# Mid-layer windowed attention: softmax normalisation moved onto the probabilities, with the reciprocal-denominator transposes and buffers removed

A Trainium2 kernel in raw Bass, reviewed for correctness before it was run.

## The reference

~~~python
import jax, jax.numpy as jnp
from jax import lax
import numpy as np
D_MODEL = 1024
BATCH = 1
SEQ = 1024
DEPTH = 2
DEC_BATCH = 8
DEC_SEQ = 16
PAST_LEN = 512
CHUNK = 64
META = 16
N_A_LAYERS = DEPTH // 2
N_B_LAYERS = DEPTH - N_A_LAYERS
A_HEADS = 4
A_DQK = D_MODEL // (2 * A_HEADS)
A_DV = D_MODEL // A_HEADS
A_QK = A_HEADS * A_DQK
A_V = A_HEADS * A_DV
A_IN = 2 * A_QK + 2 * A_V + 2 * A_HEADS
B_HEAD_DIM = 64
B_Q_HEADS = D_MODEL // B_HEAD_DIM
B_KV_HEADS = 4
B_GROUP = B_Q_HEADS // B_KV_HEADS
WINDOW = 128
WINDOW_CHUNKS = WINDOW // CHUNK
ROPE_THETA = 10000.0
D_FF = -(-8 * D_MODEL // (3 * 256)) * 256
EPS = 1e-6
F_BIAS_LO = 3.0
F_BIAS_HI = 6.0
kernel_name = 'yoco_mlstm_swa_sink_stream_step'
def rmsnorm(x, g):
    xf = x.astype(jnp.float32)
    y = xf * lax.rsqrt(jnp.mean(xf * xf, axis=-1, keepdims=True) + EPS)
    return (y * g.astype(jnp.float32)).astype(x.dtype)
def rope(x, pos):
    half = x.shape[-1] // 2
    inv = ROPE_THETA ** (-jnp.arange(half, dtype=jnp.float32) / half)
    ang = pos.astype(jnp.float32)[:, None] * inv[None, :]
    cos = jnp.cos(ang)[:, None, :]
    sin = jnp.sin(ang)[:, None, :]
    xf = x.astype(jnp.float32)
    x1, x2 = xf[..., :half], xf[..., half:]
    return jnp.concatenate([x1 * cos - x2 * sin, x2 * cos + x1 * sin], axis=-1).astype(x.dtype)
def swiglu(x, w_gu, w_dn):
    g, u = jnp.split(x @ w_gu, 2, axis=-1)
    return (jax.nn.silu(g) * u) @ w_dn
def mlstm_project(xn, w_in, b_gate):
    B, S, _ = xn.shape
    p = xn @ w_in
    q, k, v, o, gates = jnp.split(p, [A_QK, 2 * A_QK, 2 * A_QK + A_V, 2 * A_QK + 2 * A_V], axis=-1)
    heads = lambda a, d: a.reshape(B, S, A_HEADS, d).transpose(0, 2, 1, 3)
    gates = (gates.astype(jnp.float32) + b_gate.astype(jnp.float32)).transpose(0, 2, 1)
    logi = gates[:, :A_HEADS]
    logf = jax.nn.log_sigmoid(gates[:, A_HEADS:])
    return heads(q, A_DQK), heads(k, A_DQK), heads(v, A_DV), o, logi, logf
def mlstm_chunk(state, q, k, v, logi, logf):
    c, n, m = state
    L = q.shape[2]
    qf = q.astype(jnp.float32) * (A_DQK ** -0.5)
    kf = k.astype(jnp.float32)
    vf = v.astype(jnp.float32)
    b = jnp.cumsum(logf, axis=-1)
    causal = jnp.tril(jnp.ones((L, L), dtype=bool))
    dmat = jnp.where(causal, b[..., :, None] - b[..., None, :] + logi[..., None, :], -jnp.inf)
    m_inter = b + m[..., None]
    m_t = jnp.maximum(m_inter, jnp.max(dmat, axis=-1))
    w = jnp.exp(dmat - m_t[..., None])
    s_in = jnp.exp(m_inter - m_t)
    qk = jnp.einsum('bhtd,bhsd->bhts', qf, kf) * w
    num = jnp.einsum('bhts,bhse->bhte', qk, vf) + s_in[..., None] * jnp.einsum('bhtd,bhde->bhte', qf, c)
    den = jnp.sum(qk, axis=-1) + s_in * jnp.einsum('bhtd,bhd->bht', qf, n)
    h = num / jnp.maximum(jnp.abs(den), jnp.exp(-m_t))[..., None]
    m_new = m_t[..., -1]
    wl = jnp.exp(b[..., -1:] - b + logi - m_new[..., None])
    decay = jnp.exp(b[..., -1] + m - m_new)
    c_new = decay[..., None, None] * c + jnp.einsum('bhs,bhsd,bhse->bhde', wl, kf, vf)
    n_new = decay[..., None] * n + jnp.einsum('bhs,bhsd->bhd', wl, kf)
    return (c_new, n_new, m_new), h
def mlstm_scan_chunks(state, q, k, v, logi, logf):
    B, H, S = q.shape[:3]
    nc = S // CHUNK
    def to_chunks(a):
        return jnp.moveaxis(a.reshape((B, H, nc, CHUNK) + a.shape[3:]), 2, 0)
    xs = tuple(to_chunks(a) for a in (q, k, v, logi, logf))
    state, hs = lax.scan(lambda st, inp: mlstm_chunk(st, *inp), state, xs)
    return state, jnp.moveaxis(hs, 0, 2).reshape(B, H, S, A_DV)
def mlstm_out(h, o, g_head, w_out):
    B, H, S, _ = h.shape
    hn = h * lax.rsqrt(jnp.mean(h * h, axis=-1, keepdims=True) + EPS)
    hn = hn.transpose(0, 2, 1, 3).reshape(B, S, A_V) * g_head.astype(jnp.float32)
    return (jax.nn.sigmoid(o.astype(jnp.float32)) * hn).astype(o.dtype) @ w_out
def mlstm_layer_prompt(xn, w_in, b_gate, g_head, w_out):
    B = xn.shape[0]
    q, k, v, o, logi, logf = mlstm_project(xn, w_in, b_gate)
    st = (jnp.zeros((B, A_HEADS, A_DQK, A_DV), jnp.float32),
          jnp.zeros((B, A_HEADS, A_DQK), jnp.float32),
          jnp.zeros((B, A_HEADS), jnp.float32))
    st, h_meta = mlstm_chunk(st, *(a[:, :, :META] for a in (q, k, v, logi, logf)))
    st, h_real = mlstm_scan_chunks(st, *(a[:, :, META:] for a in (q, k, v, logi, logf)))
    return mlstm_out(jnp.concatenate([h_meta, h_real], axis=2), o, g_head, w_out), st
def mlstm_layer_sample(xn, st, w_in, b_gate, g_head, w_out):
    q, k, v, o, logi, logf = mlstm_project(xn, w_in, b_gate)
    st, h = mlstm_chunk(st, q, k, v, logi, logf)
    return mlstm_out(h, o, g_head, w_out), st
def shared_kv(h, g_kv, w_kv, pos):
    B, S, _ = h.shape
    kv = (rmsnorm(h, g_kv) @ w_kv).reshape(B, S, 2, B_KV_HEADS, B_HEAD_DIM)
    return rope(kv[:, :, 0], pos), kv[:, :, 1]
def sink_softmax(s_meta, s_loc, mask, sinks_r):
    s_loc = jnp.where(mask, s_loc, -jnp.inf)
    sink = jnp.broadcast_to(sinks_r, s_meta.shape[:-1] + (1,))
    p = jax.nn.softmax(jnp.concatenate([s_meta, s_loc, sink], axis=-1), axis=-1)
    return p[..., :META], p[..., META:-1]
def swa_prompt(xn, w_q, sinks, w_o, k_meta, v_meta, k_real, v_real):
    B, S, _ = xn.shape
    nc = S // CHUNK
    q = rope((xn @ w_q).reshape(B, S, B_Q_HEADS, B_HEAD_DIM), META + jnp.arange(S))
    q = q.reshape(B, nc, CHUNK, B_KV_HEADS, B_GROUP, B_HEAD_DIM)
    pad = ((0, 0), ((WINDOW_CHUNKS - 1) * CHUNK, 0), (0, 0), (0, 0))
    def band(a):
        a = jnp.pad(a, pad).reshape(B, nc + WINDOW_CHUNKS - 1, CHUNK, B_KV_HEADS, B_HEAD_DIM)
        return jnp.concatenate([a[:, i:i + nc] for i in range(WINDOW_CHUNKS)], axis=2)
    kb, vb = band(k_real), band(v_real)
    slot_chunk = jnp.arange(nc)[:, None] - (WINDOW_CHUNKS - 1) + jnp.arange(WINDOW)[None, :] // CHUNK
    mask = (slot_chunk >= 0)[:, None, :]
    scale = B_HEAD_DIM ** -0.5
    s_meta = jnp.einsum('bnqkgd,bjkd->bkgnqj', q, k_meta).astype(jnp.float32) * scale
    s_loc = jnp.einsum('bnqkgd,bnjkd->bkgnqj', q, kb).astype(jnp.float32) * scale
    sinks_r = sinks.astype(jnp.float32).reshape(1, B_KV_HEADS, B_GROUP, 1, 1, 1)
    p_meta, p_loc = sink_softmax(s_meta, s_loc, mask, sinks_r)
    out = (jnp.einsum('bkgnqj,bjkd->bnqkgd', p_meta, v_meta.astype(jnp.float32))
           + jnp.einsum('bkgnqj,bnjkd->bnqkgd', p_loc, vb.astype(jnp.float32)))
    return out.reshape(B, S, B_Q_HEADS * B_HEAD_DIM).astype(xn.dtype) @ w_o
def swa_sample(xn, w_q, sinks, w_o, k_meta, v_meta, k_loc, v_loc):
    B, T, _ = xn.shape
    q = rope((xn @ w_q).reshape(B, T, B_Q_HEADS, B_HEAD_DIM), META + PAST_LEN + jnp.arange(T))
    q = q.reshape(B, T, B_KV_HEADS, B_GROUP, B_HEAD_DIM)
    kpos = PAST_LEN - WINDOW + jnp.arange(WINDOW + T)
    qpos = PAST_LEN + jnp.arange(T)
    kc = kpos // CHUNK
    qc = qpos // CHUNK
    mask = (kpos[None, :] >= 0) & (kc[None, :] <= qc[:, None]) & (kc[None, :] > qc[:, None] - WINDOW_CHUNKS)
    scale = B_HEAD_DIM ** -0.5
    s_meta = jnp.einsum('btkgd,bjkd->bkgtj', q, k_meta).astype(jnp.float32) * scale
    s_loc = jnp.einsum('btkgd,bjkd->bkgtj', q, k_loc).astype(jnp.float32) * scale
    sinks_r = sinks.astype(jnp.float32).reshape(1, B_KV_HEADS, B_GROUP, 1, 1)
    p_meta, p_loc = sink_softmax(s_meta, s_loc, mask, sinks_r)
    out = (jnp.einsum('bkgtj,bjkd->btkgd', p_meta, v_meta.astype(jnp.float32))
           + jnp.einsum('bkgtj,bjkd->btkgd', p_loc, v_loc.astype(jnp.float32)))
    return out.reshape(B, T, B_Q_HEADS * B_HEAD_DIM).astype(xn.dtype) @ w_o
def prompt_path(x, meta_tokens, norm_mix, norm_ffn, w_gate_up, w_down, a_w_in, a_b_gate, a_g_head,
                a_w_out, g_kv, w_kv, b_w_q, b_sinks, b_w_o, g_final):
    B, S, _ = x.shape
    h = jnp.concatenate([jnp.broadcast_to(meta_tokens.astype(x.dtype)[None], (B, META, D_MODEL)), x], axis=1)
    states = []
    for l in range(DEPTH):
        if l < N_A_LAYERS:
            y, st = mlstm_layer_prompt(rmsnorm(h, norm_mix[l]), a_w_in[l], a_b_gate[l], a_g_head[l], a_w_out[l])
            states.append(st)
            h = h + y
        else:
            j = l - N_A_LAYERS
            h = h + swa_prompt(rmsnorm(h, norm_mix[l]), b_w_q[j], b_sinks[j], b_w_o[j],
                               k_meta, v_meta, k_real, v_real)
        h = h + swiglu(rmsnorm(h, norm_ffn[l]), w_gate_up[l], w_down[l])
        if l == N_A_LAYERS - 1:
            k_all, v_all = shared_kv(h, g_kv, w_kv, jnp.arange(META + S))
            k_meta, v_meta = k_all[:, :META], v_all[:, :META]
            k_real, v_real = k_all[:, META:], v_all[:, META:]
            h = h[:, META:]
    y = rmsnorm(h, g_final)
    c = jnp.stack([s[0] for s in states], axis=1)
    n = jnp.stack([s[1] for s in states], axis=1)
    m = jnp.stack([s[2] for s in states], axis=1)
    return y, c, n, m, k_meta, v_meta, k_real[:, -WINDOW:], v_real[:, -WINDOW:]
def sample_path(x, state_c, state_n, state_m, cache_meta_k, cache_meta_v, cache_win_k, cache_win_v,
                norm_mix, norm_ffn, w_gate_up, w_down, a_w_in, a_b_gate, a_g_head, a_w_out,
                g_kv, w_kv, b_w_q, b_sinks, b_w_o, g_final):
    B, T, _ = x.shape
    h = x
    states = []
    for l in range(DEPTH):
        if l < N_A_LAYERS:
            st = (state_c[:, l].astype(jnp.float32), state_n[:, l].astype(jnp.float32),
                  state_m[:, l].astype(jnp.float32))
            y, st = mlstm_layer_sample(rmsnorm(h, norm_mix[l]), st, a_w_in[l], a_b_gate[l], a_g_head[l], a_w_out[l])
            states.append(st)
            h = h + y
        else:
            j = l - N_A_LAYERS
            h = h + swa_sample(rmsnorm(h, norm_mix[l]), b_w_q[j], b_sinks[j], b_w_o[j],
                               cache_meta_k, cache_meta_v, k_loc, v_loc)
        h = h + swiglu(rmsnorm(h, norm_ffn[l]), w_gate_up[l], w_down[l])
        if l == N_A_LAYERS - 1:
            k_new, v_new = shared_kv(h, g_kv, w_kv, META + PAST_LEN + jnp.arange(T))
            k_loc = jnp.concatenate([cache_win_k.astype(k_new.dtype), k_new], axis=1)
            v_loc = jnp.concatenate([cache_win_v.astype(v_new.dtype), v_new], axis=1)
    y = rmsnorm(h, g_final)
    c = jnp.stack([s[0] for s in states], axis=1)
    n = jnp.stack([s[1] for s in states], axis=1)
    m = jnp.stack([s[2] for s in states], axis=1)
    return y, c, n, m, k_loc[:, -WINDOW:], v_loc[:, -WINDOW:]
def setup_inputs(seed: int = 0) -> dict:
    key = jax.random.key(seed)
    ks = jax.random.split(key, 32)
    nrm = lambda k, shape, s: jax.random.normal(k, shape, jnp.float32) * s
    gain = lambda k, shape: 1.0 + 0.02 * jax.random.normal(k, shape, jnp.float32)
    f_bias = jnp.linspace(F_BIAS_LO, F_BIAS_HI, A_HEADS, dtype=jnp.float32)[None, :]
    a_b_gate = jnp.concatenate([nrm(ks[20], (N_A_LAYERS, A_HEADS), 0.1),
                                f_bias + nrm(ks[21], (N_A_LAYERS, A_HEADS), 0.1)], axis=-1)
    return {
        'x_prompt': nrm(ks[0], (BATCH, SEQ, D_MODEL), 1.0),
        'x_sample': nrm(ks[1], (DEC_BATCH, DEC_SEQ, D_MODEL), 1.0),
        'state_c': nrm(ks[2], (DEC_BATCH, N_A_LAYERS, A_HEADS, A_DQK, A_DV), 0.1),
        'state_n': nrm(ks[3], (DEC_BATCH, N_A_LAYERS, A_HEADS, A_DQK), 0.5),
        'state_m': nrm(ks[4], (DEC_BATCH, N_A_LAYERS, A_HEADS), 0.5),
        'cache_meta_k': nrm(ks[5], (DEC_BATCH, META, B_KV_HEADS, B_HEAD_DIM), 1.0),
        'cache_meta_v': nrm(ks[6], (DEC_BATCH, META, B_KV_HEADS, B_HEAD_DIM), 1.0),
        'cache_win_k': nrm(ks[7], (DEC_BATCH, WINDOW, B_KV_HEADS, B_HEAD_DIM), 1.0),
        'cache_win_v': nrm(ks[8], (DEC_BATCH, WINDOW, B_KV_HEADS, B_HEAD_DIM), 1.0),
        'meta_tokens': nrm(ks[9], (META, D_MODEL), 1.0),
        'norm_mix': gain(ks[10], (DEPTH, D_MODEL)),
        'norm_ffn': gain(ks[11], (DEPTH, D_MODEL)),
        'w_gate_up': nrm(ks[12], (DEPTH, D_MODEL, 2 * D_FF), D_MODEL ** -0.5),
        'w_down': nrm(ks[13], (DEPTH, D_FF, D_MODEL), D_FF ** -0.5),
        'a_w_in': nrm(ks[14], (N_A_LAYERS, D_MODEL, A_IN), D_MODEL ** -0.5),
        'a_b_gate': a_b_gate,
        'a_g_head': gain(ks[15], (N_A_LAYERS, A_V)),
        'a_w_out': nrm(ks[16], (N_A_LAYERS, A_V, D_MODEL), A_V ** -0.5),
        'g_kv': gain(ks[17], (D_MODEL,)),
        'w_kv': nrm(ks[18], (D_MODEL, 2 * B_KV_HEADS * B_HEAD_DIM), D_MODEL ** -0.5),
        'b_w_q': nrm(ks[19], (N_B_LAYERS, D_MODEL, B_Q_HEADS * B_HEAD_DIM), D_MODEL ** -0.5),
        'b_sinks': nrm(ks[22], (N_B_LAYERS, B_Q_HEADS), 0.5),
        'b_w_o': nrm(ks[23], (N_B_LAYERS, B_Q_HEADS * B_HEAD_DIM, D_MODEL), (B_Q_HEADS * B_HEAD_DIM) ** -0.5),
        'g_final': gain(ks[24], (D_MODEL,)),
    }
def reference(x_prompt, x_sample, state_c, state_n, state_m, cache_meta_k, cache_meta_v, cache_win_k,
              cache_win_v, meta_tokens, norm_mix, norm_ffn, w_gate_up, w_down, a_w_in, a_b_gate, a_g_head,
              a_w_out, g_kv, w_kv, b_w_q, b_sinks, b_w_o, g_final):
    y_p, c_p, n_p, m_p, mk_p, mv_p, wk_p, wv_p = prompt_path(
        x_prompt, meta_tokens, norm_mix, norm_ffn, w_gate_up, w_down, a_w_in, a_b_gate, a_g_head,
        a_w_out, g_kv, w_kv, b_w_q, b_sinks, b_w_o, g_final)
    y_s, c_s, n_s, m_s, wk_s, wv_s = sample_path(
        x_sample, state_c, state_n, state_m, cache_meta_k, cache_meta_v, cache_win_k, cache_win_v,
        norm_mix, norm_ffn, w_gate_up, w_down, a_w_in, a_b_gate, a_g_head, a_w_out,
        g_kv, w_kv, b_w_q, b_sinks, b_w_o, g_final)
    return (y_p, y_s, c_p, n_p, m_p, mk_p, mv_p, wk_p, wv_p, c_s, n_s, m_s, wk_s, wv_s)
_drawn_inputs = setup_inputs
def setup_inputs(seed=0):
    import zlib
    import numpy as np
    out = dict(_drawn_inputs(seed))
    spreads = {}
    factors = {'norm_ffn': 3.058,
     'a_g_head': 4.907,
     'g_kv': 8.095,
     'b_sinks': 25.877,
     'g_final': 8.077,
     'cache_meta_k': 8.0,
     'cache_meta_v': 8.0}
    for name, (base, spread) in spreads.items():
        noise = np.random.default_rng([zlib.crc32(name.encode()), seed]).standard_normal(out[name].shape)
        drawn = base * np.exp(spread * noise) if base else spread * noise
        out[name] = __import__('jax').numpy.asarray(drawn.astype(out[name].dtype))
    for name, factor in factors.items():
        out[name] = (out[name] * factor).astype(out[name].dtype)
    return out
~~~

## The kernel before

This version passed the check below.

Parts that the change does not touch are left out, as marked.

~~~python
from contextlib import ExitStack
import numpy as np
import concourse.bass as bass
from concourse import mybir
from concourse.alu_op_type import AluOpType as ALU
F32 = mybir.dt.float32
F32R = mybir.dt.float32r
ACT = mybir.ActivationFunctionType
AX_X = mybir.AxisListType.X
ds = bass.ds
P = 128
D = 1024
KD = D // P
META, SEQ, NB, TS = 16, 1024, 8, 16
NS = NB * TS
T = META + SEQ + NS
T_S = META + SEQ
TOK_ALL = [(0, 400), (400, 384), (784, 384)]
TOK_REAL = [(META + 384 * c, 384) for c in range(3)]
HA, DQK, DV = 4, 128, 256
QSCALE = DQK ** -0.5
DFF = 2816
HD, KVH = 64, 4
CHUNK, WINDOW, PAST = 64, 128, 512
EPS = 1e-6
SCORE_SCALE = HD ** -0.5
MCH = 128
NMC = SEQ // MCH
KEPT = META + CHUNK
KW = META + WINDOW
SK = KEPT + TS
NP = SEQ // CHUNK
NSTEP = NP + 2
FIRST0, FIRST1, SPREAD1 = 16, 37, 25
OG_LOAD = {33: 0, 34: 1, 37: 2}
OG_SPLIT = {34: 0, 35: 1, 40: 2}
PM, VW, XT, PV, RD, XV = 3072, 3200, 3328, 3456, 3712, 3968
# ... lines 38 to 41 left out
def _build(nc, a, ctx, upto):
# ... lines 43 to 52 left out
    def sem(name):
        phase[0].append(nc.alloc_semaphore(name))
        return phase[0][-1]
    def run(step, *args, **kw):
        phase[0] = []
        step(*args, **kw)
        nc.clear_and_free_semaphores(phase[0])
        nc.all_engine_barrier()
    def dram(name, shape):
        return nc.dram_tensor(name, shape, F32, kind="Internal").ap()
# ... lines 63 to 79 left out
    psum = ctx.enter_context(nc.psum_tensor("psum", [P, 8, 512], F32))
# ... lines 81 to 85 left out
    S = dict(locals())
# ... lines 87 to 89 left out
class Ffn:
# ... lines 91 to 144 left out
    def weight_hi(self, act, p):
        r = self.raw_of(p)
        act.wait_ge(self.w_loaded[r], self.z["w_loaded"][r] + 16 * (p // 2 + 1))
        act.activation(self.s["wh"][:, self.slot(p), :], self.s["raw"][:, r, :], ACT.Copy).then_inc(self.w_hi, 1)
    def weight_lo(self, pool, p):
        raw, wh, wl = self.s["raw"], self.s["wh"], self.s["wl"]
# ... lines 151 to 194 left out
    def scalar(self, act, x_free, h_ready):
# ... lines 196 to 208 left out
        def hidden_hi(n2):
            for c, (t0, nt) in enumerate(tok):
                act.wait_ge(self.hid, self.z["hid"] + 3 * n2 + c + 1)
                act.activation(self.hidh[:, n2 % 2, t0:t0 + nt], self.up[:, n2 % 2, t0:t0 + nt], ACT.Copy)\
                    .then_inc(self.hid_hi, 1)
        if not self.early:
# ... lines 215 to 434 left out
class Mid:
    def __init__(self, nc, a, s, f):
        self.nc, self.a, self.s, self.f = nc, a, s, f
        at, sem = s["at"], s["sem"]
        self.h, self.xh, self.xl, self.raw, self.wh, self.wl = (s[x] for x in ("h", "xh", "xl", "raw", "wh", "wl"))
        self.psum, self.ident, self.gains, self.rstd = (s[x] for x in ("psum", "ident", "gains", "rstd"))
        self.flat = self.psum[:].rearrange("p b n -> p (b n)")
        self.og_d = s["og_d"]
        self.kvq_d = s["dram"]("kvq_d", (6, P, T))
        self.groups = [(0, 0), (0, 1), (1, 0), (1, 1), (0, 2), (1, 2)] + [(n, c) for n in range(2, 12) for c in range(3)]
        self.NPROJ = len(self.groups)
        for half in range(2):
            for block in range(2):
                self.groups += [(12 + 4 * half + 2 * block + j // 2, c, j) for c in range(3) for j in range(4)]
        self.NG = len(self.groups)
        self.NP_W = 20
        self.last = [max(g for g, x in enumerate(self.groups) if x[0] == p) for p in range(self.NP_W)]
        self.wslot = [0, 1, 2] + [(p - 3) % 2 for p in range(3, 12)] + [1, 0, 2, 0, 1, 2, 0, 1]
        place = s["x_end"]
        self.kv, place = at("mid_kv", [P, 2, T], F32, place)
        self.q, place = at("mid_q", [P, 2, 2 * NSTEP, CHUNK], F32, place)
        self.kct, _ = at("mid_k_cached", [KEPT, NB, 2 * P], F32, s["x_end"] + 4 * T * 4)
        self.sq, _ = at("mid_sq", [P, 2, 400], F32, s["x_end"] + 2 * T * 4)
        self.pb, place = at("mid_prob", [P, 2, 4, KW], F32, place)
        self.pt, place = at("mid_prob_turned", [P, 4, P], F32, place)
        self.mv, place = at("mid_meta_prob_and_v", [P, 2 * P], F32, place)
        self.kw, place = at("mid_k_window", [P, 2, KW], F32, place)
        self.rb, place = at("mid_rden_rows", [P, 2 * P], F32, place)
        self.ogt, place = at("mid_out", [P, 2, 4, CHUNK], F32, place)
        self.st, place = at("mid_stats", [P, 2, 8, 4], F32, place)
        self.swp, place = at("mid_swapped", [P, 400], F32, place)
        self.vm, place = at("mid_v_meta", [P, 2, P], F32, place)
        ks1, place = at("mid_k_decode1", [P, NB, SK], F32, place)
        self.rx, place = at("mid_rden_spread", [P, 4, HD], F32, place)
        self.pm, place = at("mid_prob_meta", [P, 4, 32], F32, place)
        place = max(place, f.end)
        tables = place
        self.cosr, place = at("mid_cos", [P, T], F32, place)
        self.sinr, place = at("mid_sin", [P, T], F32, place)
        vct1, _ = at("mid_v_cached1", [SK, NB, P], F32, tables)
        self.acc, _ = at("mid_acc", [P, T], F32, place)
        self.stg, place = at("mid_staged", [P, T], F32, place)
        row0, place = at("mid_rows0", [P, P], F32, place)
        row1, row_at = at("mid_rows1", [P, P], F32, s["wh_at"] + 2 * D * 4 + NB * SK * 4)
        row2, row_at = at("mid_rows2", [P, P], F32, row_at)
        self.rows = (row0, row1, row2)
        self.sink, place = at("mid_sink", [P, 2, 8], F32, place)
        self.sinkd, place = at("mid_sink_decode", [P, 2, 8], F32, place)
        ks0, _ = at("mid_k_decode0", [P, NB, SK], F32, s["wh_at"] + 2 * D * 4)
        vct0, _ = at("mid_v_cached0", [SK, NB, P], F32, s["wl_at"] + 2 * D * 4)
        self.ks, self.vct = (ks0, ks1), (vct0, vct1)
        share = s["share"]
        self.w_loaded, self.w_hi, self.w_lo = share["w_loaded"], share["w_hi"], share["w_lo"]
        self.x_hi, self.x_lo, self.x_sq, self.x_sum = (share[x] for x in ("x_hi", "x_lo", "x_sq", "x_sum"))
        self.total, self.root, self.rst = share["total"], share["root"], share["rst"]
        self.w_scaled = sem("mid_w_scaled")
        self.z = f.after
        counts = dict(w_hi=20, w_lo=40, x_hi=24, x_lo=24, x_sq=24, x_sum=22, total=3, root=3, rst=11)
        self.after = {x: n if x == "w_loaded" else n + counts.get(x, 0) for x, n in self.z.items()}
        self.after["w_loaded"] = [self.z["w_loaded"][r] + sum(16 * self.pieces(p) for p in range(self.NP_W) if self.raw_of(p) == r)
                                  for r in range(2)]
        self.tab_ld = sem("mid_tables_loaded")
        self.done, self.evac = sem("mid_group_done"), sem("mid_group_evac")
        self.rope, self.swapped = sem("mid_rope_products"), sem("mid_rope_swapped")
        self.tst = [sem(f"mid_staged_stored{c}") for c in range(3)]
        self.kvl = [sem(f"mid_kvq_loaded{c}") for c in range(3)]
        self.kwd = sem("mid_pool_k_window")
        self.sc, self.ptd, self.pmd, self.pv = (sem("mid_pe_" + x) for x in (
            "scores", "p_turned", "meta_v_rden_turned", "values"))
        self.spr = sem("mid_pool_meta_and_rden_spread")
        self.mx, self.neg, self.dsk, self.den, self.rdn, self.pts, self.ogn = (sem("mid_dve_" + x) for x in (
            "max", "neg_max", "sink_less_max", "den", "rden", "p_turned", "out"))
        self.ex, self.es, self.pmc = (sem("mid_act_" + x) for x in ("exp", "sink", "meta_v_rden"))
        self.og_st = [sem(f"mid_out_stored{u}") for u in range(2)]
        self.og_ld = [sem(f"mid_out_loaded{c}") for c in range(3)]
        self.chi, self.clo = sem("mid_out_chunk_hi"), sem("mid_out_chunk_lo")
        self.shi, self.slo = sem("mid_out_step_hi"), sem("mid_out_step_lo")
        self.rt, self.rowc = sem("mid_rows_turned"), sem("mid_rows")
        self.row_st = [sem(f"mid_rows_stored{j}") for j in range(3)]
        self.vml = sem("mid_v_meta_loaded")
        self.first_ld, self.kct_t, self.ksc, self.ksn = (sem("mid_" + x) for x in (
            "sinks_and_k_cached_loaded", "k_cached_turned", "k_cached_placed", "k_new_placed"))
        self.vcl = [sem(f"mid_v_cached_loaded{p}") for p in range(2)]
        self.at_score, self.at_turn, self.at_value = {}, {}, {}
        for z in range(2 * NSTEP):
            slot = FIRST0 + z if z < NSTEP else FIRST1 + ((z - NSTEP) * SPREAD1) // NSTEP
            self.at_score[slot], self.at_turn[slot + 2], self.at_value[slot + 3] = z, z, z
        self.row_slots = {}
        for pair, x, slot in ((0, 0, 9), (0, 1, 12), (1, 0, 20), (1, 1, 23)):
            self.row_slots[slot] = (pair, x, (0,))
            self.row_slots[slot + (1 if pair == 0 else 2)] = (pair, x, (1, 2))
    def step(self, z):
        pair, i = z // NSTEP, z % NSTEP
        dec = i >= NP
        d = i - NP
        t0 = (T_S if dec else META) + CHUNK * (d if dec else i)
        w0 = META if i == 0 else META + CHUNK * (i - 1)
        wn = CHUNK if i == 0 else WINDOW
        width = SK if dec else META + wn
        return pair, i, dec, d, t0, w0, wn, width, (2 if i >= 12 else i // 6)
    def prompts(self, z):
        return NP * (z // NSTEP) + min(z % NSTEP, NP)
# ... lines 537 to 558 left out
    def load(self, sp, p):
# ... lines 560 to 565 left out
        if p < 12:
# ... lines 567 to 571 left out
            else:
                w = a["b_w_q"][0].rearrange("(k p) n -> p k n", p=P)
                for hf in range(2):
                    c0 = (8 * pair + 4 * hf + j - 2) * HD
                    sp.dma_start(v[:, :, HD * hf:HD * hf + HD], w[:, :, c0:c0 + HD]).then_inc(self.w_loaded[r], 16)
        else:
            half, two = (p - 12) // 4, (p - 12) % 4
            w = a["b_w_o"][0].rearrange("(x m d) n -> x d m n", m=4, d=HD)
            for hf in range(2):
                sp.dma_start(dst[HD * hf:HD * hf + HD, :].rearrange("p (m n) -> p m n", m=4),
                             w[2 * half + hf, :, :, 2 * P * two:2 * P * two + 2 * P]).then_inc(self.w_loaded[r], 16)
    def loads_before(self, p):
        return sum(16 * self.pieces(q) for q in range(p + 1) if q % 2 == p % 2)
    def weight_scale(self, pool, p):
        pool.wait_ge(self.w_loaded[self.raw_of(p)], self.z["w_loaded"][self.raw_of(p)] + self.loads_before(p))
        v = self.raw[:, self.raw_of(p), :].rearrange("p (k n) -> p k n", k=KD)
        pool.tensor_tensor(v, v, self.gains[:, 3 if p % 6 < 2 else 4, :].unsqueeze(2).to_broadcast([P, KD, P]),
                           ALU.mult).then_inc(self.w_scaled, 1)
    def weight_hi(self, act, p):
# ... lines 591 to 602 left out
        else:
            act.wait_ge(self.done, self.hi_at(p) + 1)
        act.activation(self.wh[:, self.wslot[p], :], self.raw[:, self.raw_of(p), :], ACT.Copy).then_inc(self.w_hi, 1)
    def weight_lo(self, pool, p):
        pool.wait_ge(self.w_hi, self.z["w_hi"] + p + 1)
# ... lines 608 to 611 left out
    def sync(self, sp):
# ... lines 613 to 619 left out
        with nc.allow_non_contiguous_dma("sinks"):
            for j in range(2):
                sp.dma_start(self.sink[CHUNK * j:CHUNK * j + CHUNK, 0, :], sinks[0:1, j, :].to_broadcast([CHUNK, 8]))\
                    .then_inc(self.first_ld, 16)
                for b in range(4):
                    q = 2 * TS * b + TS * j
                    sp.dma_start(self.sinkd[q:q + TS, 0, :], sinks[0:1, j, :].to_broadcast([TS, 8])).then_inc(self.first_ld, 16)
        sp.wait_ge(f.dn_done, 24 * f.passes)
        sp.dma_start(self.kct[0:META], a["cache_meta_k"].rearrange("b t h d -> t b (h d)")).then_inc(self.first_ld, 16)
# ... lines 629 to 637 left out
        def store_rows(pair, x, items):
# ... lines 639 to 641 left out
            for j in items:
                sp.wait_ge(self.rowc, k + j + 1)
                if j == 0:
                    sp.dma_start(a[m][0].rearrange("t h d -> t (h d)")[:, cols], self.rows[0][0:META, :])\
                        .then_inc(self.row_st[0], 16)
                    if x == 1:
                        sp.wait_ge(self.x_sum, self.z["x_sum"] + 22)
                        for mp in range(2):
                            for hf in range(2):
                                q = CHUNK * mp + 32 * hf
                                sp.dma_start(self.vm[q:q + META, pair, HD * hf:HD * hf + HD],
                                             self.rows[0][0:META, HD * hf:HD * hf + HD]).then_inc(self.vml, 16)
                elif j == 1:
                    sp.dma_start(a[w][0].rearrange("t h d -> t (h d)")[:, cols], self.rows[1][:])\
# ... lines 656 to 660 left out
        for g in range(self.NG):
# ... lines 662 to 686 left out
            if g in self.at_value and self.at_value[g] < NSTEP:
                z = self.at_value[g]
                t0 = self.step(z)[4]
                sp.wait_ge(self.ogn, z + 1)
                sp.dma_start(self.og_d[0:4, :, t0:t0 + CHUNK].rearrange("m p t -> p m t"), self.ogt[:, z % 2])\
                    .then_inc(self.og_st[z % 2], 16)
            if 33 <= g < 36:
                c = g - 33
                t0, nt = TOK_ALL[c]
                sp.wait_ge(self.tst[c], 16 * 6)
                sp.wait_ge(self.pmd, min(6 * c + 7, NSTEP))
                sp.dma_start(self.kv[:, :, t0:t0 + nt], self.kvq_d[0:2, :, t0:t0 + nt].rearrange("n p t -> p n t"))\
                    .then_inc(self.kvl[c], 16)
                for m in range(4):
# ... lines 701 to 710 left out
    def gpsimd(self, pool):
# ... lines 712 to 719 left out
                pool.tensor_tensor(acc, acc, self.sq[:, n % 2, 0:nt], ALU.add).then_inc(self.x_sum, 1)
        def window(z):
            pair, i, dec, d, t0, w0, wn, width, c = self.step(z)
            if dec:
                return
            u = i % 2
            if pair == 0:
                pool.wait_ge(self.evac, 5)
            else:
                for q in range(c + 1):
                    pool.wait_ge(self.kvl[q], self.q_loaded(q))
            if z >= 2:
                pool.wait_ge(self.sc, z - 1)
            if i < 2:
                pool.tensor_copy(self.kw[:, u, 0:META], self.kv[:, 0, 0:META])
            pool.tensor_copy(self.kw[:, u, META:META + wn], self.kv[:, 0, w0:w0 + wn]).then_inc(self.kwd, 1)
        def spread(z):
            u = z % 2
            pool.wait_ge(self.ex, z + 1)
            pool.wait_ge(self.pmd, z)
            if z % NSTEP < NP:
                pool.tensor_copy(self.pm[:], self.pb[:, u, :, 0:32])
            pool.wait_ge(self.rdn, z + 1)
            pool.tensor_copy(self.rx[:], self.st[:, u, 7, :].unsqueeze(2).to_broadcast([P, 4, HD])).then_inc(self.spr, 1)
        def new_keys(pair):
            if pair == 0:
                pool.wait_ge(self.evac, 5)
                pool.wait_ge(self.ksc, 2)
            else:
                pool.wait_ge(self.kvl[2], self.q_loaded(2))
            pool.tensor_copy(self.ks[pair][:, :, KEPT:SK], self.kv[:, 0, T_S:T].rearrange("p (b t) -> p b t", t=TS))\
                .then_inc(self.ksn, 1)
        self.weight_scale(pool, 0)
        self.weight_lo(pool, 0)
        self.weight_scale(pool, 1)
        sums(0)
        sums(1)
        self.weight_lo(pool, 1)
        self.weight_scale(pool, 2)
        sums(2)
        self.weight_lo(pool, 2)
        pool.memset(self.vm[:], 0.0).then_inc(self.x_sum, 1)
# ... lines 762 to 779 left out
    def scalar(self, act):
        f = self.f
        psum, flat = self.psum, self.flat
        def x_split(c):
            t0, nt = TOK_ALL[c]
            act.wait_ge(f.dn_evac, 24 * (f.passes - 1) + 8 * (c + 1))
            for k in range(KD):
                act.activation(self.xh[:, k, t0:t0 + nt], self.h[:, k, t0:t0 + nt], ACT.Copy).then_inc(self.x_hi, 1)
        def squares(c):
            t0, nt = TOK_ALL[c]
# ... lines 790 to 800 left out
        def swap(g):
# ... lines 802 to 805 left out
            act.wait_ge(self.rope, 2 * self.ropes(g) - 1)
            act.wait_ge(self.evac, g)
            for q in range(4):
                o, i = 32 * q, 32 * (q ^ 1)
                x = act.activation(self.swp[o:o + 32, 0:nt], psum[i:i + 32, self.bank(g), 0:nt], ACT.Copy)
            x.then_inc(self.swapped, 1)
        def step_hi(z):
            t0 = self.step(z)[4]
            act.wait_ge(self.ogn, z + 1)
            act.wait_ge(self.done, self.NPROJ)
            act.activation(self.xh[:, 4:8, t0:t0 + CHUNK], self.ogt[:, z % 2], ACT.Copy).then_inc(self.shi, 1)
        def meta_v_rden(z):
            pair, i, dec, d, t0, w0, wn, width, c = self.step(z)
            act.wait_ge(self.pmd, z + 1)
            act.wait_ge(self.pv, z)
            act.wait_ge(self.ogn, z)
            if i == 0:
                act.activation(self.mv[:, 0:P], flat[:, PM:PM + P], ACT.Copy)
                act.activation(self.mv[0:wn, P:2 * P], flat[0:wn, VW:VW + P], ACT.Copy)
            elif not dec:
                act.activation(self.mv[:], flat[:, PM:PM + 2 * P], ACT.Copy)
            act.activation(self.rb[:], flat[:, RD:RD + 2 * P], ACT.Copy).then_inc(self.pmc, 1)
        def exponentials(z):
            pair, i, dec, d, t0, w0, wn, width, c = self.step(z)
            u = z % 2
            act.wait_ge(self.neg, z + 1)
            if z >= 2:
                act.wait_ge(self.ptd, z - 1)
                act.wait_ge(self.spr, z - 1)
            for un in range(4):
                x = act.activation(self.pb[:, u, un, 0:width], psum[:, 3 + un % 2, width * (un // 2):width * (un // 2 + 1)],
                                   ACT.Exp, scale=SCORE_SCALE, bias=self.st[:, u, 1, un:un + 1],
                                   accum_out=self.st[:, u, 3, un:un + 1])
            x.then_inc(self.ex, 1)
            act.wait_ge(self.dsk, z + 1)
            act.activation(self.st[:, u, 5, :], self.st[:, u, 4, :], ACT.Exp).then_inc(self.es, 1)
        def chunk_hi(c):
            t0, nt = TOK_REAL[c]
            act.wait_ge(self.og_ld[c], 16)
            act.activation(self.xh[:, 0:4, t0:t0 + nt], self.xl[:, 0:4, t0:t0 + nt].bitcast(F32), ACT.Copy).then_inc(self.chi, 1)
        self.weight_hi(act, 0)
        x_split(0)
# ... lines 848 to 888 left out
    def tensor(self, pe):
        f = self.f
        psum, flat, ident = self.psum, self.flat, self.ident
        def total(c):
            t0, nt = TOK_ALL[c]
# ... lines 894 to 935 left out
        def turn_cached(pair):
# ... lines 937 to 940 left out
            for b in range(NB):
                x = pe.transpose(psum[:, 3 + b // 4, (b % 4) * KEPT:(b % 4 + 1) * KEPT],
                                 self.kct[:, b, P * pair:P * pair + P], ident[0:KEPT, 0:KEPT])
            x.then_inc(self.kct_t, 1)
        def turn_rows(g, pair, x, items):
            k = 3 * (2 * pair + x)
            for j in items:
# ... lines 948 to 952 left out
                if k + j >= 2:
                    pe.wait_ge(self.rowc, k + j - 1)
                src = self.kv[:, x, t0:t0 + n] if pair == 0 else self.stg[:, t0:t0 + n]
                for seen, sem in ((self.at_turn, self.pmc), (self.at_value, self.ogn)):
                    if g - 1 in seen:
                        pe.wait_ge(sem, seen[g - 1] + 1)
                o = (XT, XV)[(k + j) % 2]
                pe.transpose(flat[0:n, o:o + P], src, ident[:]).then_inc(self.rt, 1)
        def scores(z):
            pair, i, dec, d, t0, w0, wn, width, c = self.step(z)
            u = i % 2
            if z:
                pe.wait_ge(self.ex, z)
            if pair == 0:
                pe.wait_ge(self.evac, 16 + c)
# ... lines 968 to 970 left out
            if dec:
                pe.wait_ge(self.ksn, pair + 1)
                for mp in range(2):
                    for b in range(4):
                        for hf in range(2):
                            half = HD * hf
                            new = self.q[half:half + HD, mp, 2 * NP + 2 * d:2 * NP + 2 * d + 2, :].rearrange("p i t -> p (i t)")
                            x = pe.matmul(psum[32 * b:32 * b + 32, 3 + hf, SK * mp:SK * mp + SK],
                                          new[:, 32 * b:32 * b + 32],
                                          self.ks[pair][half:half + HD, 4 * d + b, :], start=True, stop=True)
            else:
                pe.wait_ge(self.kwd, self.prompts(z) + 1)
                for mp in range(2):
                    for hf in range(2):
                        half = HD * hf
                        x = pe.matmul(psum[:, 3 + hf, width * mp:width * mp + width],
                                      self.q[half:half + HD, mp, 2 * i:2 * i + 2, :].rearrange("p i t -> p (i t)"),
                                      self.kw[half:half + HD, u, 0:width], start=True, stop=True)
            x.then_inc(self.sc, 1)
        def turns(z):
            pair, i, dec, d, t0, w0, wn, width, c = self.step(z)
            u = z % 2
            pe.wait_ge(self.ex, z + 1)
            pe.wait_ge(self.pts, z)
            lo = 0 if dec else META
            n = width - lo
            for un in range(4):
                x = pe.transpose(psum[0:n, 5, P * un:P * un + P], self.pb[:, u, un, lo:width], ident[:])
            x.then_inc(self.ptd, 1)
            pe.wait_ge(self.pmc, z)
            pe.wait_ge(self.ogn, z)
            pe.wait_ge(self.spr, z + 1)
            if not dec:
                pe.transpose(flat[:, PM:PM + P], self.pm[:].rearrange("p u k -> p (u k)"), ident[:])
                pe.transpose(flat[0:wn, VW:VW + P], self.kv[:, 1, w0:w0 + wn], ident[:])
            for mp in range(2):
                x = pe.transpose(flat[:, RD + P * mp:RD + P * mp + P],
                                 self.rx[:, 2 * mp:2 * mp + 2, :].rearrange("p u d -> p (u d)"), ident[:])
            x.then_inc(self.pmd, 1)
        def values(z):
            pair, i, dec, d, t0, w0, wn, width, c = self.step(z)
            pe.wait_ge(self.pts, z + 1)
            pe.wait_ge(self.pmc, z + 1)
            pe.wait_ge(self.ogn, z)
            outs = [[flat[HD * hf:HD * hf + HD, PV + P * mp:PV + P * mp + P] for hf in range(2)] for mp in range(2)]
            if dec:
                pe.wait_ge(self.vcl[pair], 32)
                for mp in range(2):
                    for b in range(4):
                        for hf in range(2):
                            x = pe.matmul(outs[mp][hf][:, 32 * b:32 * b + 32],
                                          self.vct[pair][:, 4 * d + b, HD * hf:HD * hf + HD],
                                          self.pt[0:SK, 2 * mp + hf, 32 * b:32 * b + 32], start=True, stop=True)
            else:
                pe.wait_ge(self.vml, 64 * (pair + 1))
                for mp in range(2):
                    for hf in range(2):
                        pe.matmul(outs[mp][hf], self.mv[0:wn, P + HD * hf:P + HD * hf + HD],
                                  self.pt[0:wn, 2 * mp + hf, :], start=True, stop=False)
                for mp in range(2):
                    rows = slice(CHUNK * mp, CHUNK * mp + CHUNK)
                    x = pe.matmul(flat[:, PV + P * mp:PV + P * mp + P], self.vm[rows, pair, :], self.mv[rows, 0:P],
                                  start=False, stop=True)
            x.then_inc(self.pv, 1)
# ... lines 1035 to 1069 left out
    def vector(self, dve):
        psum, flat = self.psum, self.flat
        def tables(c):
            t0, nt = TOK_ALL[c]
# ... lines 1074 to 1080 left out
        def leave(g):
# ... lines 1082 to 1095 left out
            if n % 6 == 1:
                dst = self.kv[:, 1, t0:t0 + nt] if n == 1 else self.stg[:, t0:t0 + nt]
                dve.tensor_tensor(dst, psum[:, self.bank(g), 0:nt], self.rstd[:, t0:t0 + nt], ALU.mult).then_inc(self.evac, 1)
            else:
                dve.tensor_tensor(self.stg[:, t0:t0 + nt], psum[:, self.bank(g), 0:nt], self.cosr[:, t0:t0 + nt], ALU.mult).then_inc(self.rope, 1)
        def leave_rope(g):
# ... lines 1102 to 1110 left out
            if n < 2 or n >= 6:
                dst = self.kv[:, 0, t0:t0 + nt] if n == 0 else x
                dve.tensor_tensor(dst, x, self.swp[:, 0:nt], ALU.add).then_inc(self.evac, 1)
                return
# ... lines 1115 to 1124 left out
        def place_rows(pair, x, items):
            k = 3 * (2 * pair + x)
            for j in items:
                n = META if j == 0 else P
                o = (XT, XV)[(k + j) % 2]
                dve.wait_ge(self.rt, k + j + 1)
                if k:
                    dve.wait_ge(self.row_st[j], 16 * (k // 3) * (NB if j == 2 else 1))
                    if j == 0 and k == 6:
                        dve.wait_ge(self.vml, 64)
                dve.tensor_copy(self.rows[j][0:n, :], flat[0:n, o:o + P]).then_inc(self.rowc, 1)
        def out(z):
            pair, i, dec, d, t0, w0, wn, width, c = self.step(z)
            u = z % 2
            dve.wait_ge(self.pv, z + 1)
            dve.wait_ge(self.pmc, z + 1)
            if 2 <= z < NSTEP + 2:
                dve.wait_ge(self.og_st[u], 16 * (z // 2))
            elif z >= NSTEP + 2:
                dve.wait_ge(self.shi, z - NSTEP - 1)
            if dec:
                for mp in range(2):
                    v = lambda x: x.rearrange("p (s j t) -> p s j t", s=4, j=2)
                    x = dve.tensor_tensor(self.ogt[:, u, 2 * mp:2 * mp + 2, :].rearrange("p j (s t) -> p s j t", s=4),
                                          v(flat[:, PV + P * mp:PV + P * mp + P]), v(self.rb[:, P * mp:P * mp + P]), ALU.mult)
                x.then_inc(self.ogn, 1)
            else:
                dve.tensor_tensor(self.ogt[:, u].rearrange("p m t -> p (m t)"), flat[:, PV:PV + 2 * P], self.rb[:], ALU.mult)\
                    .then_inc(self.ogn, 1)
        def step_lo(z):
            t0 = self.step(z)[4]
            dve.wait_ge(self.shi, z - NSTEP + 1)
            dve.tensor_tensor(self.xl[:, 4:8, t0:t0 + CHUNK], self.ogt[:, z % 2], self.xh[:, 4:8, t0:t0 + CHUNK].bitcast(F32),
                              ALU.subtract).then_inc(self.slo, 1)
        def chunk_lo(c):
            t0, nt = TOK_REAL[c]
            x = self.xl[:, 0:4, t0:t0 + nt]
            dve.wait_ge(self.chi, c + 1)
            dve.tensor_tensor(x, x.bitcast(F32), self.xh[:, 0:4, t0:t0 + nt].bitcast(F32), ALU.subtract).then_inc(self.clo, 1)
        def turned(z):
            pair, i, dec, d, t0, w0, wn, width, c = self.step(z)
            n = SK if dec else wn
            dve.wait_ge(self.ptd, z + 1)
            dve.wait_ge(self.pv, z)
            dve.tensor_copy(self.pt[0:n].rearrange("p u r -> p (u r)"), psum[0:n, 5, :]).then_inc(self.pts, 1)
        def maxima(z):
            pair, i, dec, d, t0, w0, wn, width, c = self.step(z)
            u = z % 2
            st = self.st
            pairs = lambda x: x.rearrange("p (hf mp) -> p mp hf", mp=2)
            units = lambda x: x.rearrange("p (mp hf) -> p mp hf", hf=2)
            sink = self.sinkd if dec else self.sink
            dve.wait_ge(self.sc, z + 1)
            dve.tensor_reduce(st[:, u, 0, :].rearrange("p (mp hf) -> p hf mp", hf=2),
                              psum[:, 3:5, 0:2 * width].rearrange("p b (mp k) -> p b mp k", mp=2), AX_X, ALU.max)\
                .then_inc(self.mx, 1)
            dve.wait_ge(self.mx, z + 1)
# ... lines 1182 to 1186 left out
        def denominators(z):
            u = z % 2
            dve.wait_ge(self.ex, z + 1)
            dve.wait_ge(self.es, z + 1)
            dve.tensor_tensor(self.st[:, u, 6, :], self.st[:, u, 3, :], self.st[:, u, 5, :], ALU.add).then_inc(self.den, 1)
            dve.wait_ge(self.den, z + 1)
            if z >= 2:
                dve.wait_ge(self.spr, z - 1)
            dve.reciprocal(self.st[:, u, 7, :], self.st[:, u, 6, :]).then_inc(self.rdn, 1)
        for k in range(KD):
            self.x_low(dve, 2, k)
# ... lines 1198 to 1230 left out
def front(nc, a, s):
    at, sem, psum, ident, ones, h = s["at"], s["sem"], s["psum"], s["ident"], s["ones"], s["h"]
    xh, xl, raw, wh, wl = s["xh"], s["xl"], s["raw"], s["wh"], s["wl"]
    rstd, gains, epsc, powc = s["rstd"], s["gains"], s["epsc"], s["powc"]
# ... lines 1235 to 1241 left out
    CW = 400
# ... lines 1243 to 1256 left out
    CS = sb("decode_state", [P, NB, E1])
    C = sb("state", [P, 2, E1])
# ... lines 1259 to 1279 left out
    NT = 33
# ... lines 1281 to 1286 left out
    NG = len(groups)
# ... lines 1288 to 1291 left out
    SPILL = 5
    DB = 3
    KB, VB, NBK, UB = 3, 4, (5, 6), 7
    WAVES = ((0, 2, 4), (6, 1, 3), (5, 7))
    SEQ_AT = {b: i for i, b in enumerate(b for wave in WAVES for b in wave)}
    WAVE_BANK = (UB, NBK[0], VB)
    STEPS = [(0, META)] + [(META + MCH * c, MCH) for c in range(NMC)] + [(T_S, NS)]
# ... lines 1299 to 1349 left out
    CH = list(TOK_ALL)
    XT = [("meta", 0, META)] + [("prompt", META + P * i, P) for i in range(8)] + [("sample", T_S, P)]
    CHUNK_X = [range(0, 4), range(4, 7), range(7, 10)]
    def w_waits(n):
        return (n // 2 + 1) * 16 if n % 2 else 32 + (n // 2) * 16
    with nc.Block() as block:
        @block.sync
        def _(sp):
# ... lines 1358 to 1401 left out
            def load_rows(hd):
                u = hd % 2
                if hd >= 2:
                    sp.wait_ge(csu, NB * (hd - 1))
                    sp.wait_ge(numd, 10 * (hd - 1))
                    sp.wait_ge(kwd, 10 * (hd - 1))
                sp.dma_start(exb[:, u, :], row_d[0, hd].rearrange("(x t) -> x t", x=1).to_broadcast([P, T]))\
                    .then_inc(nm_ld[u], 16)
                sp.dma_start(sib[:, u, :], row_d[1, hd].rearrange("(x t) -> x t", x=1).to_broadcast([P, T]))\
# ... lines 1411 to 1525 left out
        def _(act):
# ... lines 1527 to 1533 left out
            def w_split(n):
                act.wait_ge(w_ld[n % 2], w_waits(n))
                if n >= 3:
                    act.wait_ge(done, last_group[n - 3] + 1)
                act.activation(wh[:, slot_of(n), :], raw[:, n % 2, :], ACT.Copy).then_inc(w_hi, 1)
            def x_squares(c):
                act.wait_ge(x_in[c], 16 * len(CHUNK_X[c]))
# ... lines 1541 to 1624 left out
            for g in range(15, NG + 1):
# ... lines 1626 to 1663 left out
                if g == S0 + HG * HA + 1:
                    act.wait_ge(ntd, 1)
                    act.activation(n_rows[:], psum[0:NB * HA + HA, KB, 0:P], ACT.Copy).then_inc(nrd, 1)
                if OUT0 - 2 <= g <= OUT0:
                    c = g - (OUT0 - 2)
# ... lines 1669 to 1677 left out
        def _(pool):
            pool.memset(weight_tile(raw[:, 0, :]), 0.0).then_inc(gz, 1)
            pool.memset(ident[:], 0.0).then_inc(idz, 1)
            pool.wait_ge(idz, 1)
            pool.affine_select(out=ident[:], in_=ident[:], compare_op=ALU.not_equal, fill=1.0, base=0,
# ... lines 1683 to 1765 left out
        def _(pe):
# ... lines 1767 to 1821 left out
            def front_part(e):
# ... lines 1823 to 1828 left out
                if e and st == 0:
                    pe.wait_ge(hsd, e)
                pe.transpose(psum[0:n, KB, 0:P], qkv[:, u, 1, 0:n], ident[:]).then_inc(ktd, 1)
                if e:
                    pe.wait_ge(prd, e)
# ... lines 1834 to 1876 left out
            pe.wait_ge(gl, 112)
            pe.transpose(psum[:, UB, 0:6 * KD + NB * HA], grow[:], ident[0:6 * KD + NB * HA, 0:6 * KD + NB * HA]).then_inc(grt, 1)
            turn_x(0)
            group(0)
# ... lines 1881 to 1890 left out
            for g in range(6, NG):
# ... lines 1892 to 1906 left out
                if g == S0 + HG * HA + 1:
                    pe.wait_ge(nco, HA)
                    pe.wait_ge(hsd, 10 * HA)
                    pe.transpose(psum[0:NB * HA + HA, KB, 0:P], n_out[:], ident[:]).then_inc(ntd, 1)
                group(g)
                if st is not None and st <= 9:
# ... lines 1913 to 1919 left out
        def _(dve):
# ... lines 1921 to 1993 left out
            def row_step(i):
# ... lines 1995 to 2015 left out
                elif i == 3:
# ... lines 2017 to 2024 left out
                    dve.tensor_tensor(v(t1[:, T_S:T], TS), v(nm[:, T_S:T], TS),
                                      sm[:].unsqueeze(2).to_broadcast([HA, NB, TS]), ALU.add).then_inc(rd, 1)
                else:
                    dve.tensor_tensor(rows[0:HA, :], gi[:], bb[:], ALU.subtract).then_inc(rd, 1)
# ... lines 2029 to 2171 left out
def final(nc, a, s):
# ... lines 2173 to 2180 left out
    NT = (T - META) // P
    with nc.Block() as block:
        @block.sync
        def _(sp):
            sp.dma_start(gf[:], a["g_final"].rearrange("(a d) -> a d", a=1).to_broadcast([P, D])).then_inc(gl, 16)
            for i in range(NT):
                sp.wait_ge(ev, 2 * i + 2)
# ... lines 2188 to 2236 left out
OUTS = [("y_p", (1, SEQ, D)), ("y_s", (NB, TS, D)),
# ... lines 2238 to 2242 left out
def rotary_tables():
    pos = np.concatenate([np.arange(T_S), np.tile(META + PAST + np.arange(TS), NB)]).astype(np.float32)
# ... lines 2245 to 2253 left out
def kernel(**inputs):
# ... lines 2255 to 2258 left out
    for n, v in host_inputs(inputs).items():
        arrays["in_" + n] = v
        aps[n] = nc.dram_tensor("in_" + n, v.shape, mybir.dt.from_np(v.dtype), kind="ExternalInput").ap()
    for n, shape in OUTS:
        aps[n] = nc.dram_tensor(n, shape, F32, kind="ExternalOutput").ap()
# ... lines 2264 to 2267 left out
~~~

## The change

The attention step used to spread 1/den over 64 columns, transpose it on TensorE, evacuate it on ScalarE and multiply it into the output. The new version has GpSimd multiply the probabilities by 1/den in place before they are transposed, so the output only has to be copied out of PSUM. This removes two transposes and one activation per step, along with the `rb` and `rx` tiles. Decode steps then have no meta/V work, so they advance the shared step counters with a bare `sem_inc`.

~~~diff
--- before.py
+++ after.py
@@ -458,15 +458,13 @@
         self.pb, place = at("mid_prob", [P, 2, 4, KW], F32, place)
         self.pt, place = at("mid_prob_turned", [P, 4, P], F32, place)
         self.mv, place = at("mid_meta_prob_and_v", [P, 2 * P], F32, place)
         self.kw, place = at("mid_k_window", [P, 2, KW], F32, place)
-        self.rb, place = at("mid_rden_rows", [P, 2 * P], F32, place)
         self.ogt, place = at("mid_out", [P, 2, 4, CHUNK], F32, place)
         self.st, place = at("mid_stats", [P, 2, 8, 4], F32, place)
         self.swp, place = at("mid_swapped", [P, 400], F32, place)
         self.vm, place = at("mid_v_meta", [P, 2, P], F32, place)
         ks1, place = at("mid_k_decode1", [P, NB, SK], F32, place)
-        self.rx, place = at("mid_rden_spread", [P, 4, HD], F32, place)
         self.pm, place = at("mid_prob_meta", [P, 4, 32], F32, place)
         place = max(place, f.end)
         tables = place
         self.cosr, place = at("mid_cos", [P, T], F32, place)
@@ -500,9 +498,9 @@
         self.kvl = [sem(f"mid_kvq_loaded{c}") for c in range(3)]
         self.kwd = sem("mid_pool_k_window")
         self.sc, self.ptd, self.pmd, self.pv = (sem("mid_pe_" + x) for x in (
             "scores", "p_turned", "meta_v_rden_turned", "values"))
-        self.spr = sem("mid_pool_meta_and_rden_spread")
+        self.nrm, self.spr = sem("mid_pool_p_normalised"), sem("mid_pool_meta_spread")
         self.mx, self.neg, self.dsk, self.den, self.rdn, self.pts, self.ogn = (sem("mid_dve_" + x) for x in (
             "max", "neg_max", "sink_less_max", "den", "rden", "p_turned", "out"))
         self.ex, self.es, self.pmc = (sem("mid_act_" + x) for x in ("exp", "sink", "meta_v_rden"))
         self.og_st = [sem(f"mid_out_stored{u}") for u in range(2)]
@@ -734,14 +732,20 @@
                 pool.tensor_copy(self.kw[:, u, 0:META], self.kv[:, 0, 0:META])
             pool.tensor_copy(self.kw[:, u, META:META + wn], self.kv[:, 0, w0:w0 + wn]).then_inc(self.kwd, 1)
         def spread(z):
             u = z % 2
+            width = self.step(z)[7]
             pool.wait_ge(self.ex, z + 1)
-            pool.wait_ge(self.pmd, z)
+            pool.wait_ge(self.rdn, z + 1)
+            prob = self.pb[:, u, :, 0:width]
+            pool.tensor_tensor(prob, prob, self.st[:, u, 7, :].unsqueeze(2).to_broadcast([P, 4, width]), ALU.mult)\
+                .then_inc(self.nrm, 1)
             if z % NSTEP < NP:
-                pool.tensor_copy(self.pm[:], self.pb[:, u, :, 0:32])
-            pool.wait_ge(self.rdn, z + 1)
-            pool.tensor_copy(self.rx[:], self.st[:, u, 7, :].unsqueeze(2).to_broadcast([P, 4, HD])).then_inc(self.spr, 1)
+                pool.wait_ge(self.nrm, z + 1)
+                pool.wait_ge(self.pmd, z)
+                pool.tensor_copy(self.pm[:], self.pb[:, u, :, 0:32]).then_inc(self.spr, 1)
+            else:
+                pool.sem_inc(self.spr, 1)
         def new_keys(pair):
             if pair == 0:
                 pool.wait_ge(self.evac, 5)
                 pool.wait_ge(self.ksc, 2)
@@ -820,12 +824,13 @@
             act.wait_ge(self.pv, z)
             act.wait_ge(self.ogn, z)
             if i == 0:
                 act.activation(self.mv[:, 0:P], flat[:, PM:PM + P], ACT.Copy)
-                act.activation(self.mv[0:wn, P:2 * P], flat[0:wn, VW:VW + P], ACT.Copy)
+                act.activation(self.mv[0:wn, P:2 * P], flat[0:wn, VW:VW + P], ACT.Copy).then_inc(self.pmc, 1)
             elif not dec:
-                act.activation(self.mv[:], flat[:, PM:PM + 2 * P], ACT.Copy)
-            act.activation(self.rb[:], flat[:, RD:RD + 2 * P], ACT.Copy).then_inc(self.pmc, 1)
+                act.activation(self.mv[:], flat[:, PM:PM + 2 * P], ACT.Copy).then_inc(self.pmc, 1)
+            else:
+                act.sem_inc(self.pmc, 1)
         def exponentials(z):
             pair, i, dec, d, t0, w0, wn, width, c = self.step(z)
             u = z % 2
             act.wait_ge(self.neg, z + 1)
@@ -989,9 +994,9 @@
             x.then_inc(self.sc, 1)
         def turns(z):
             pair, i, dec, d, t0, w0, wn, width, c = self.step(z)
             u = z % 2
-            pe.wait_ge(self.ex, z + 1)
+            pe.wait_ge(self.nrm, z + 1)
             pe.wait_ge(self.pts, z)
             lo = 0 if dec else META
             n = width - lo
             for un in range(4):
@@ -1001,13 +1006,11 @@
             pe.wait_ge(self.ogn, z)
             pe.wait_ge(self.spr, z + 1)
             if not dec:
                 pe.transpose(flat[:, PM:PM + P], self.pm[:].rearrange("p u k -> p (u k)"), ident[:])
-                pe.transpose(flat[0:wn, VW:VW + P], self.kv[:, 1, w0:w0 + wn], ident[:])
-            for mp in range(2):
-                x = pe.transpose(flat[:, RD + P * mp:RD + P * mp + P],
-                                 self.rx[:, 2 * mp:2 * mp + 2, :].rearrange("p u d -> p (u d)"), ident[:])
-            x.then_inc(self.pmd, 1)
+                pe.transpose(flat[0:wn, VW:VW + P], self.kv[:, 1, w0:w0 + wn], ident[:]).then_inc(self.pmd, 1)
+            else:
+                pe.sem_inc(self.pmd, 1)
         def values(z):
             pair, i, dec, d, t0, w0, wn, width, c = self.step(z)
             pe.wait_ge(self.pts, z + 1)
             pe.wait_ge(self.pmc, z + 1)
@@ -1144,13 +1147,13 @@
                 dve.wait_ge(self.shi, z - NSTEP - 1)
             if dec:
                 for mp in range(2):
                     v = lambda x: x.rearrange("p (s j t) -> p s j t", s=4, j=2)
-                    x = dve.tensor_tensor(self.ogt[:, u, 2 * mp:2 * mp + 2, :].rearrange("p j (s t) -> p s j t", s=4),
-                                          v(flat[:, PV + P * mp:PV + P * mp + P]), v(self.rb[:, P * mp:P * mp + P]), ALU.mult)
+                    x = dve.tensor_copy(self.ogt[:, u, 2 * mp:2 * mp + 2, :].rearrange("p j (s t) -> p s j t", s=4),
+                                        v(flat[:, PV + P * mp:PV + P * mp + P]))
                 x.then_inc(self.ogn, 1)
             else:
-                dve.tensor_tensor(self.ogt[:, u].rearrange("p m t -> p (m t)"), flat[:, PV:PV + 2 * P], self.rb[:], ALU.mult)\
+                dve.tensor_copy(self.ogt[:, u].rearrange("p m t -> p (m t)"), flat[:, PV:PV + 2 * P])\
                     .then_inc(self.ogn, 1)
         def step_lo(z):
             t0 = self.step(z)[4]
             dve.wait_ge(self.shi, z - NSTEP + 1)
~~~

## The check

The check is the build for the chip, then a run in the instruction-level simulator with its race detector on. The run must end, and the outputs must be finite and agree with the reference within bounds. The ways it can end:

A. it passes
B. a data race: two accesses to the same memory (SBUF, PSUM or DRAM) that nothing orders, a PSUM bank conflict among them
C. a semaphore race: a wait that different increments can meet, or an increment or clear that is not ordered with a wait and can change what the wait sees
D. deadlock or hang: instructions wait on each other for ever, whether the build finds the cycle, the simulator stops, or the run times out
E. NaN or inf turns up in an output or on the way
F. wrong values: finite, but they differ from the reference by more than the check allows
G. a read of memory that was never written or still holds another tile's data, or an access out of bounds
H. the build refuses the kernel: no space, an operand or instruction that the hardware rules do not allow, or a check of the builder such as low-precision accumulation
I. the chip stops the program with an error

## The review, before the run

**Algebra and shapes.** `st[:, u, 7, :]` holds one reciprocal per unit `un`. `pb[:, u, un, :]` uses the same unit order, and `accum_out` fills `st[..., 3, un]` before scaling. The broadcast to `[P, 4, width]` matches widths 80, 144 and 96. The `pm` copy follows the scaling, so meta and local terms are both normalised. `out` therefore becomes a plain copy, and the decode rearrangement is unchanged.

**`pb` in place.**
- ScalarE writes it, and GpSimd waits `ex >= z+1`.
- The same-engine read for `pm` is guarded by `pool.wait_ge(self.nrm, z + 1)`.
- TensorE now waits `nrm >= z+1` instead of `ex`.
- Reuse by `exponentials(z+2)` waits `ptd >= z+1`, which follows `nrm >= z+1`, and also `spr >= z+1`. Safe.

**`st[..., 7]` reuse.** After a decode step, `spr` no longer proves that the multiply has finished. `denominators(z)` also waits `ex >= z+1`. That needs `ptd >= z-1`, which needs `nrm >= z-1`, so the read is over.

**`pmd` and `pmc`.** PE raises `pmd` for step z only after `pmc >= z`. ScalarE raises `pmc` for step z only after `pmd >= z+1`. The two alternate strictly, so a decode `sem_inc` cannot stand in for a pending transpose or activation. SP's `pmd >= 18` before reloading `kv` needs all 16 prompt transposes plus the two decode increments. `pm` is protected at z=18 by `pmd >= 18`.

**`spr`, the least trusted place.** At z=15 it is raised by a `tensor_copy` completion. At z=16 it is raised by `pool.sem_inc(self.spr, 1)`. In `spread(16)` GpSimd waits only `ex >= 17` and `rdn >= 17` before its increment, and these need only `spr >= 15`. Scores(16) is at slot 32, ahead of turns(15) at slot 33, so PE order does not help.

The Trainium skill's PSUM page says a sequencer instruction waits for dispatch of earlier engine work, not for its completion. On paper the z=16 increment could meet `spr >= 16` while the z=15 `pm` copy is in flight. That would release turns(15) or exponentials(17) early. z=33 to 34 has the same shape.

In time, scores, maxima and four exponentials lie between the two. A detector that treats one queue's increments as in order stays quiet. One that separates sequencer from engine increments would report it.

**Deadlock.** `ptd >= z+1` now depends on `rdn >= z+1`. VectorE must therefore run `denominators(z)` before `turned(z)`. That loop is not shown. Scores sit at slot s and turns at s+2, and the natural place for denominators is s or s+1, which is fine. The reverse order would hang at z=0. ScalarE gains no new dependency, because `exponentials` already needed `spr`. GpSimd's prompt wait set is the same apart from its own `nrm`, and decode drops `pmd`.

**PSUM.** Bank 5 is still guarded by `pts`. Bank 6 writes still wait `pmc`, `ogn` and `spr`. The RD traffic in bank 7 is gone. `values` still opens each group with `start=True`, so its accumulation does not depend on the removed RD writes.

**Layout.** `ogt`, `st`, `swp`, `vm` and `ks1` move down 1 KiB and `pm` moves 2 KiB. The tables still start at `max(place, f.end)`. One early write among the moved tiles is the `vm` memset. It follows `sums(2)`, which rests on the last FFN evacuation, so an alias with an FFN tile is ordered. `sq` and `kct` use offsets from `x_end` and do not move.

**Initialisation and numerics.** Every column read was written at that step's width. The maximum appears to include the sink (the "sink_less_max" statistic), so the denominator stays well away from zero. Scaling before rather than after the sum changes only fp32 rounding.

**Build.** GpSimd touches SBUF only. One semaphore is added. `sem_inc` appears nowhere else in the visible code, a small risk.

Chances: A 63, B 4, C 17, D 9, E 1, F 1, G 1, H 4, I 0.

Forecast: A

## The result

The version failed with a semaphore race.

~~~text
SemaphoreRace: Pool (I-4625) increments semaphore 224:mid_pool_meta_spread from 16 to 17 and is not ordered after PE (I-15267)'s wait for it >= 16, which can be met by Pool (I-4618) (incremented it to 16) and also by this update: on hardware the wait may pass after either.
~~~

## The repair

A later version passed the same check. Against the failing version:

~~~diff
--- before.py
+++ after.py
@@ -733,21 +733,21 @@
             pool.tensor_copy(self.kw[:, u, META:META + wn], self.kv[:, 0, w0:w0 + wn]).then_inc(self.kwd, 1)
         def spread(z):
             u = z % 2
             width = self.step(z)[7]
             pool.wait_ge(self.ex, z + 1)
             pool.wait_ge(self.rdn, z + 1)
             prob = self.pb[:, u, :, 0:width]
             pool.tensor_tensor(prob, prob, self.st[:, u, 7, :].unsqueeze(2).to_broadcast([P, 4, width]), ALU.mult)\
                 .then_inc(self.nrm, 1)
+            pool.wait_ge(self.pmd, z)
             if z % NSTEP < NP:
                 pool.wait_ge(self.nrm, z + 1)
-                pool.wait_ge(self.pmd, z)
                 pool.tensor_copy(self.pm[:], self.pb[:, u, :, 0:32]).then_inc(self.spr, 1)
             else:
                 pool.sem_inc(self.spr, 1)
         def new_keys(pair):
             if pair == 0:
                 pool.wait_ge(self.evac, 5)
                 pool.wait_ge(self.ksc, 2)
             else:
                 pool.wait_ge(self.kvl[2], self.q_loaded(2))
~~~

## Why

**The fault.** In the failing `spread(z)`, a decode step raises `spr` with no `pmd` wait in front of it. The line `pool.wait_ge(self.pmd, z)` had moved inside the prompt branch, and the other branch is only `pool.sem_inc(self.spr, 1)`. Before the change, every trip passed the `pmd` wait ahead of its increment.

**The count.** `spr` goes up once per step. Steps z = 0 to 15 are the first pair's prompt steps, because `NP` is 16. Step 15's `tensor_copy` into `pm` therefore takes `spr` to 16, and step 16, the first decode step, takes it from 16 to 17 with the bare `sem_inc`. Those are the two Pool updates in the message. The PE wait for `>= 16` is `pe.wait_ge(self.spr, z + 1)` in `turns(15)`.

**What fails to order them.** Before the step-16 increment, GpSimd waits for `ex >= 17` and `rdn >= 17`.
- `exponentials(16)` needs `neg >= 17`, `ptd >= 15` and `spr >= 15`.
- `scores(16)` sits at slot 32 and `turns(15)` at slot 33.
- So the printed lines allow step 16 to reach `rdn` without the copy of step 15 finishing and without `turns(15)` passing its wait.

The two updates also differ in kind. One fires when an engine instruction completes. The Trainium skill's page "PSUM — Partial Sum Buffer" says that a sequencer instruction waits only for earlier work to be dispatched. The bare increment can therefore arrive first, take the count from 15 to 16, and release `turns(15)` while `pm` is still being written.

The second pair has the same two updates, step 33's copy and step 34's `sem_inc`. There `scores(34)` and `turns(33)` both sit at slot 59, and the order within a slot is not printed. Whether the same gap is there is not settled by the printed lines; if the turns come first, PE order closes it. The printed message does not reach this pair.

**The repair.** It hoists `pool.wait_ge(self.pmd, z)` above the branch. At z = 16 it requires `pmd >= 16`, which the VW transpose of `turns(15)` raises. That transpose stands after PE's `spr >= 16` wait in PE program order. The increment to 17 now follows that wait, and so follows the copy that met it. At z = 17 the same holds through `pe.sem_inc(self.pmd, 1)` in `turns(16)`.

This cures the fault, because it restores a real dependency. The multiply still precedes the `pmd` wait, so `turns(z)` can still get `nrm`. For prompt steps the wait only moves ahead of the `nrm` wait; both still precede the copy.

**What has nothing to do with it.** The algebra, the removed tiles and the plain output copies are unchanged in the repaired version. So are the bare increments of `pmd` and `pmc`. Those alternate: `turns(16)` waits `pmc >= 16`, which ScalarE raises only after `pmd >= 16`, and ScalarE raises `pmc` at step 16 only after `pmd >= 17`.

**What is not settled.** The detector's exact rule is not printed. As far as the printed lines show, it does not demand that every increment follow every lower wait. In the passing versions `exponentials(3)` waits `spr >= 2`, and no printed line orders the increment to 3 after that wait. Consecutive increments there are ordered with each other through `pmd`, which fits what passed but does not prove the rule. Whether a completion-attached increment at decode steps, without the `pmd` wait, would have passed is not run.

## On a chip

It could do harm: if the bare increment overtook the copy's completion, TensorE could transpose a partly written or stale `pm` and give finite but wrong meta-token terms, and ScalarE could overwrite `pb` while the copy still reads it. This rests on the skill's PSUM page, which says that a sequencer instruction is no completion signal for earlier engine work, and on the wait lines in the code. How often the timing would allow it is not shown.

## The review in hindsight

The review named the cause exactly: `spr`, step 15's copy against step 16's `sem_inc`, and the wait `spr >= 16`. Its remark that z = 33 to 34 has the same shape is not settled by the printed lines, since `scores(34)` and `turns(33)` share slot 59. It called this the least trusted place and still forecast A, with 17 for C.

The step that went wrong was "In time, scores, maxima and four exponentials lie between the two." This put elapsed time in the place of an order. No printed line makes that chain wait for the copy: `exponentials(16)` needs only `spr >= 15`, and the copy is itself held back by `pmd >= 15`. The next two sentences rightly left the detector's rule open, but the forecast then leaned on the lenient one, although the page just cited separates sequencer increments from engine completions.

The lost edge was also seen and filed under deadlock: "decode drops `pmd`". Asking what that wait had ordered in the old `spread` would have shown that it tied each `spr` increment to PE's previous `spr` wait.

The alternation argument for `pmd` and `pmc` was right, and the repaired version passed with those increments unchanged.

## What to carry to other kernels

When a branch replaces an engine instruction's completion increment with a bare `sem_inc`, check that the bare increment is ordered after the previous increment of that semaphore has landed. With no wait or drain that covers it, a sequencer increment says that earlier work on its queue was dispatched, not that it completed. Before moving a wait into one arm of a branch, list what it ordered besides the buffer it seems to guard. Other work lying between two increments in time is no substitute for a wait.
